# A change to a kernel

A Trainium2 kernel in Tile. Each change is traced through the code before it is run; then its result is given, and at the end why.

## The inputs

From the reference program:

~~~python
D_MODEL = 1024
BATCH = 1
SEQ = 256
DEPTH = 2
HEAD_DIM = 64
N_DIFF_HEADS = 4
DIFF_QK_WIDTH = N_DIFF_HEADS * 2 * HEAD_DIM
DIFF_V_WIDTH = N_DIFF_HEADS * 2 * HEAD_DIM
N_DIL_HEADS = 8
DIL_WIDTH = N_DIL_HEADS * HEAD_DIM
MIX_WIDTH = DIFF_V_WIDTH + DIL_WIDTH
PROJ_WIDTH = 2 * DIFF_QK_WIDTH + DIFF_V_WIDTH + 3 * DIL_WIDTH
DIL_PATTERNS = ((128, 1), (512, 4), (2048, 16))
Q_BLOCK = 128
D_FF = 2816
ROPE_THETA = 10000.0
EPS = 1e-6
SUBLN_EPS = 1e-5
LAMBDA_STD = 0.1
NEG_INF = -1e30
kernel_name = 'hybrid_diffattn_dilated_macaron'
_drawn_inputs = setup_inputs
def setup_inputs(seed: int = 0) -> dict:
    key = jax.random.key(seed)
    ks = jax.random.split(key, 24)
    f32 = jnp.float32
    def nrm(k, shape, scale):
        return jax.random.normal(k, shape, f32) * scale
    def gain(k, shape):
        return 1.0 + 0.02 * jax.random.normal(k, shape, f32)
    return {
        'x': jax.random.normal(ks[0], (BATCH, SEQ, D_MODEL), f32),
        'positions': jnp.arange(SEQ, dtype=jnp.int32),
        'ffn1_norm': gain(ks[1], (DEPTH, D_MODEL)),
        'ffn1_gate': nrm(ks[2], (DEPTH, D_MODEL, D_FF), D_MODEL ** -0.5),
        'ffn1_up': nrm(ks[3], (DEPTH, D_MODEL, D_FF), D_MODEL ** -0.5),
        'ffn1_down': nrm(ks[4], (DEPTH, D_FF, D_MODEL), D_FF ** -0.5),
        'mix_norm': gain(ks[5], (DEPTH, D_MODEL)),
        'w_in': nrm(ks[6], (DEPTH, D_MODEL, PROJ_WIDTH), D_MODEL ** -0.5),
        'lambda_q1': nrm(ks[7], (DEPTH, HEAD_DIM), LAMBDA_STD),
        'lambda_k1': nrm(ks[8], (DEPTH, HEAD_DIM), LAMBDA_STD),
        'lambda_q2': nrm(ks[9], (DEPTH, HEAD_DIM), LAMBDA_STD),
        'lambda_k2': nrm(ks[10], (DEPTH, HEAD_DIM), LAMBDA_STD),
        'subln_gain': gain(ks[11], (DEPTH, 2 * HEAD_DIM)),
        'dil_gain': gain(ks[12], (DEPTH, DIL_WIDTH)),
        'w_out': nrm(ks[13], (DEPTH, MIX_WIDTH, D_MODEL), MIX_WIDTH ** -0.5),
        'ffn2_norm': gain(ks[14], (DEPTH, D_MODEL)),
        'ffn2_gate': nrm(ks[15], (DEPTH, D_MODEL, D_FF), D_MODEL ** -0.5),
        'ffn2_up': nrm(ks[16], (DEPTH, D_MODEL, D_FF), D_MODEL ** -0.5),
        'ffn2_down': nrm(ks[17], (DEPTH, D_FF, D_MODEL), D_FF ** -0.5),
        'final_norm': gain(ks[18], (D_MODEL,)),
    }
def setup_inputs(seed=0):
    import zlib
    import numpy as np
    out = dict(_drawn_inputs(seed))
    spreads = {}
    factors = {'ffn1_norm': 4.203,
     'lambda_q2': 5.68,
     'subln_gain': 19.28,
     'dil_gain': 16.077,
     'ffn2_norm': 6.978,
     'final_norm': 8.395}
    for name, (base, spread) in spreads.items():
        noise = np.random.default_rng([zlib.crc32(name.encode()), seed]).standard_normal(out[name].shape)
        drawn = base * np.exp(spread * noise) if base else spread * noise
        out[name] = __import__('jax').numpy.asarray(drawn.astype(out[name].dtype))
    for name, factor in factors.items():
        out[name] = (out[name] * factor).astype(out[name].dtype)
    return out
~~~

## The kernel

This version passes the check below. Parts that the changes do not touch are left out, as marked.

~~~python
import math
from contextlib import ExitStack
import numpy as np
import concourse.bass as bass
import concourse.tile as tile
from concourse import mybir
from concourse.masks import make_identity
from concourse._compat import with_exitstack
F32 = mybir.dt.float32
F32R = mybir.dt.float32r
BF16 = mybir.dt.bfloat16
I32 = mybir.dt.int32
# ... lines 13 to 16 left out
P = 128
D = 1024
S = 256
DEPTH = 2
DFF = 2816
HD = 64
# ... lines 23 to 25 left out
KD = D // P
KF = DFF // P
NT = S // P
THETA = 10000.0
EPS = 1e-6
SUBLN_EPS = 1e-5
NEG = -1e30
# ... lines 33 to 39 stand in the diff
    parts, rest = [], 2.0 * math.pi
    for n in (9, 21, 33, 45):
        c = math.floor(rest * 2.0**n) / 2.0**n
        parts.append(c)
        rest -= c
    return parts
@with_exitstack
def trunk_kernel(ctx: ExitStack, tc: tile.TileContext, a: dict, out: bass.AP):
    nc = tc.nc
    V, A, T, G = nc.vector, nc.scalar, nc.tensor, nc.gpsimd
    cpool = ctx.enter_context(tc.tile_pool(name="cpool", bufs=1))
    wpool = ctx.enter_context(tc.tile_pool(name="wpool", bufs=1))
    spool = ctx.enter_context(tc.tile_pool(name="spool", bufs=2))
    big = ctx.enter_context(tc.tile_pool(name="big", bufs=1))
    pp = ctx.enter_context(tc.tile_pool(name="pp", bufs=1, space=PSUM))
    def acc(name):
        return pp.tile([P, 512], F32, tag="acc", name=name, bufs=4)
    def trb(name):
        return pp.tile([P, 512], F32, tag="tr", name=name, bufs=2)
    def scb(name):
        return pp.tile([P, 512], F32, tag="sc", name=name, bufs=2)
# ... lines 61 to 66 stand in the diff
    make_identity(nc, ident)
    xt = cpool.tile([P, NT, D], F32, tag="xt", name="xt")
    x = cpool.tile([P, KD, S], F32, tag="x", name="x")
    expo = cpool.tile([P, 4], F32, tag="expo", name="expo")
# ... lines 71 to 76 stand in the diff
    gains = cpool.tile([P, 6 * KD], F32, tag="gains", name="gains")
    stream = []
    for l in range(DEPTH):
        def ffn_w(gate, up, down, rows):
            for c in range(DFF // GU):
                for kh in range(2):
                    stream.append(("gu", (gate, up), l, c, kh))
            if rows:
                for kp in range(HK):
                    stream.append(("row", down, l, kp))
            else:
                for hf in range(2):
                    for k, n in DOWN:
                        stream.append(("half", down, l, hf, k, n))
        ffn_w("ffn1_gate", "ffn1_up", "ffn1_down", False)
        for c in (3, 4, 0, 1, 5, 2):
            for kh in range(2):
                stream.append(("col", "w_in", l, c, kh))
        for hf in range(2):
            for k in (4, 0):
                stream.append(("half", "w_out", l, hf, k, 4))
# ... lines 98 to 104 stand in the diff
        raw = wpool.tile([P, 2048], F32, tag="raw", name=f"raw{i}", bufs=3)
        n = 2048
        if s[0] == "gu":
            (gate, up), l, c, kh = s[1:]
# ... lines 109 to 114 stand in the diff
                        a[w][l, kh * 512 + k * P:kh * 512 + (k + nk) * P, c * GU:(c + 1) * GU].rearrange(
                            "(k p) c -> p k c", p=P),
                    )
        elif s[0] == "col":
            w, l, c, kh = s[1:]
            nc.sync.dma_start(
                raw.rearrange("p (k c) -> p k c", c=512),
                a[w][l, kh * 512:(kh + 1) * 512, c * 512:(c + 1) * 512].rearrange("(k p) c -> p k c", p=P),
            )
        elif s[0] == "half":
            w, l, hf, k, nk = s[1:]
            n = nk * 512
            nc.sync.dma_start(
                raw[:, :n].rearrange("p (k c) -> p k c", c=512),
                a[w][l, k * P:(k + nk) * P, hf * 512:(hf + 1) * 512].rearrange("(k p) c -> p k c", p=P),
            )
        else:
            w, l, kp = s[1:]
            nc.sync.dma_start(
                raw.rearrange("p (k c) -> p k c", c=D),
                a[w][l, kp * 256:(kp + 1) * 256, :].rearrange("(k p) c -> p k c", p=P),
            )
        raws.extend((raw[:, h * 1024:(h + 1) * 1024], f"{i}{h}") for h in range(n // 1024))
    def split_next():
        while not raws:
            load()
        raw, name = raws.pop(0)
        hi = wpool.tile([P, 1024], F32R, tag="hi", name=f"hi{name}", bufs=8)
        lo = wpool.tile([P, 1024], F32R, tag="lo", name=f"lo{name}", bufs=8)
        split.append((hi, lo))
        return (lambda: A.copy(hi, raw)), (lambda: V.tensor_sub(lo, raw, hi.bitcast(F32)))
    total = sum(s[5] // 2 if s[0] == "half" else 2 for s in stream)
    def take(n):
        while len(split) < state["taken"] + n:
            for f in split_next():
                f()
        state["taken"] += n
        return split[state["taken"] - n:state["taken"]]
    def free(n):
        state["freed"] += n
    def tick(n):
        got = []
        while len(got) < n and len(split) < min(state["freed"] + 8, total):
            got.append(split_next())
        return got
    def ticks(n):
        for one in tick(n):
            for f in one:
                f()
    def mm3(ps, xh, xl, wh, wl, start, stop):
        T.matmul(ps, xh, wh, start=start, stop=False)
        T.matmul(ps, xh, wl, start=False, stop=False)
        T.matmul(ps, xl, wh, start=False, stop=stop)
    def rstd_of(ss, n, eps, w, name):
        ms = spool.tile([P, 4], F32, tag="ms", name=f"ms_{name}", bufs=4)
        r = spool.tile([P, 4], F32, tag="rs", name=f"rs_{name}", bufs=4)
        V.tensor_scalar(ms[:, :w], ss[:, :w], 1.0 / n, eps, op0=ALU.mult, op1=ALU.add)
        G.tensor_tensor(r[:, :w], ms[:, :w], expo[:, :w], ALU.pow)
        return r
    def sumsq(src, n, name):
        ss = spool.tile([P, 4], F32, tag="ss", name=f"ss_{name}", bufs=4)
        junk = spool.tile([P, 512], BF16, tag="junk", name=f"junk_{name}", bufs=1)
        A.activation(junk[:, :n], src, AF.Square, accum_out=ss[:, 0:1])
        return ss
    class Normed:
        def __init__(self, gcol, name):
            self.gcol, self.name = gcol, name
            self.xs = [None] * KD
            self.r = self.row = self.sq = None
        def high(self, k, src):
            g = gains[:, self.gcol + k:self.gcol + k + 1]
            self.xs[k] = big.tile([P, 2, S], F32R, tag=f"xs{k}", name=f"xs{k}_{self.name}")
            A.activation(self.xs[k][:, 0], src, AF.Copy, scale=g)
        def low(self, k, src):
            g = gains[:, self.gcol + k:self.gcol + k + 1]
            xs = self.xs[k]
            V.scalar_tensor_tensor(xs[:, 1], src, g, xs[:, 0].bitcast(F32), op0=ALU.mult, op1=ALU.subtract)
        def square(self, k):
            if self.sq is None:
                self.sq = spool.tile([P, S], F32, tag="sq", name=f"sq_{self.name}", bufs=2)
                A.square(self.sq, x[:, k])
            else:
                one = spool.tile([P, S], F32, tag="sqk", name=f"sq{k}_{self.name}", bufs=2)
                A.square(one, x[:, k])
                G.tensor_add(self.sq, self.sq, one)
        def scale(self):
            if self.r is None:
                ps = trb(f"ssp_{self.name}")
                for t in range(NT):
                    T.matmul(ps[:, 2 * t:2 * t + 1], self.sq[:, t * P:(t + 1) * P], ones[:, 0:1], start=True, stop=True)
                self.r = rstd_of(ps.rearrange("p (t o) -> p t o", o=2)[:, 0:NT, 0], D, EPS, NT, self.name)
        def diag(self):
            self.dg = spool.tile([P, S], F32, tag="diag", name=f"diag_{self.name}", bufs=1)
            for t in range(NT):
                V.tensor_scalar(self.dg[:, t * P:(t + 1) * P], ident, self.r[:, t:t + 1], None, op0=ALU.mult)
        def scale_row(self):
            pr = trb(f"rowp_{self.name}")
            T.matmul(pr[:, :S], ones, self.dg, start=True, stop=True)
            self.row = spool.tile([P, S], F32, tag="row", name=f"row_{self.name}", bufs=2)
            A.copy(self.row, pr[:, :S])
    def mmw(ps, xs, wh, wl, start, stop):
        def low():
            T.matmul(ps[:, :S], wl, xs[:, 0], start=False, stop=False)
        def high():
            T.matmul(ps, wh, xs.rearrange("p j s -> p (j s)"), start=start, stop=stop)
# ... lines 220 to 226 stand in the diff
        def __init__(self, nm):
            self.nm, self.tiles, self.n = nm, [], 0
        def next(self):
            f = len(self.tiles)
            for tag, n in ROOMS:
                if f < n:
                    break
                f -= n
            if f == 0:
                self.cur = room(tag, [n, 2, S], F32R, f"h{tag}_{self.nm}")
            self.tiles.append(self.cur[:, f])
# ... lines 238 to 247 stand in the diff
        def finish(f, psg, psu):
            g = spool.tile([P, S], F32, tag="g", name=f"g{f}_{nm}", bufs=2)
            u = spool.tile([P, S], F32, tag="u", name=f"u{f}_{nm}", bufs=2)
            V.tensor_add(g, psg[:, :S], half_of(psg, f"g{f}_{nm}"))
# ... lines 252 to 262 stand in the diff
            hb = hid.next()
# ... lines 264 to 269 stand in the diff
            for i, (fi, j, ks) in enumerate(ORDERS["whole" if c else first]):
                f = 2 * c + fi
                if (fi, j) not in pss:
                    place = acc
                    if first == "first" and f == 2:
                        place = trb
# ... lines 276 to 299 stand in the diff
                meanwhile[c]()
# ... lines 301 to 307 stand in the diff
                w = take(len(ks) // 2)
                last = gi == len(groups) - 1
                for d in range(4):
                    for i, k in enumerate(ks):
                        hi, lo = w[i // 2]
# ... lines 313 to 347 stand in the diff
            for hf in range(2):
                ps = trb(f"xb{t}{hf}")
                for k in range(4):
                    T.transpose(ps[:, k * P:(k + 1) * P], x[:, hf * 4 + k, t * P:(t + 1) * P], ident)
                A.copy(xt[:, t, hf * 512:(hf + 1) * 512], ps)
    def last_down(hs, nx, gain):
        rh = spool.tile([P, NT], F32, tag="rh", name="rh", bufs=1)
        V.tensor_scalar(rh, nx.r[:, :NT], 0.5, None, op0=ALU.mult)
        accs = [acc(f"dn{n}_last") for n in range(4)] + [scb("dn4_last")]
        pieces = [[(accs[0], 0, 512), (accs[1], 512, 512)],
                  [(accs[2], 0, 512), (accs[3], 512, 256), (accs[4], 768, 256)]]
        for gi, kps in enumerate([(0,)] + [(k, k + 1) for k in range(1, HK, 2)]):
            w = take(2 * len(kps))
            end = kps[-1] == HK - 1
            for t in range(NT):
                tsl = slice(t * P, (t + 1) * P)
                ss = spool.tile([P, 4], F32, tag="ss", name=f"ss_fin{t}", bufs=4) if end else None
                for pi, (ps, c0, n) in enumerate(pieces[t]):
                    ps = ps[:, :n]
                    for i, (hi, lo) in enumerate(w):
                        k = 2 * kps[0] + i
                        mm3(ps, hs[k][:, 0, tsl], hs[k][:, 1, tsl], hi[:, c0:c0 + n], lo[:, c0:c0 + n], k == 0, k == KF - 1)
                    if end:
                        xs = xt[:, t, c0:c0 + n]
                        V.scalar_tensor_tensor(xs, ps, rh[:, t:t + 1], xs, op0=ALU.mult, op1=ALU.add)
                        junk = spool.tile([P, 512], BF16, tag="junk", name=f"junkf{t}{pi}", bufs=1)
                        A.activation(junk[:, :n], xs, AF.Square, accum_out=ss[:, pi:pi + 1])
                        V.tensor_mul(xs, xs, gain[c0 // 512][:, c0 % 512:c0 % 512 + n])
                if end:
                    V.reduce_sum(ss[:, 3:4], ss[:, 0:len(pieces[t])], axis=AX.X)
                    r = rstd_of(ss[:, 3:4], D, EPS, 1, f"fin{t}")
                    V.tensor_scalar(xt[:, t, 0:640], xt[:, t, 0:640], r[:, 0:1], None, op0=ALU.mult)
# ... lines 380 to 393 stand in the diff
        made = []
        def tmp(name):
            made.append(name)
            return rt[:, len(made) - 1]
# ... lines 398 to 434 stand in the diff
        for j in range(2):
            vq = spool.tile([P, HD], F32, tag="lamv", name=f"lamq{l}{j}", bufs=4)
            vk = spool.tile([P, HD], F32, tag="lamv", name=f"lamk{l}{j}", bufs=4)
            nc.sync.dma_start(vq, a[f"lambda_q{j + 1}"][l].partition_broadcast(P))
            nc.sync.dma_start(vk, a[f"lambda_k{j + 1}"][l].partition_broadcast(P))
            pr = spool.tile([P, HD], F32, tag="lamv", name=f"lamp{l}{j}", bufs=4)
            V.tensor_mul(pr, vq, vk)
            V.reduce_sum(d[:, j:j + 1], pr, axis=AX.X)
        e = spool.tile([P, 2], F32, tag="lame", name=f"lame{l}", bufs=2)
        A.activation(e, d, AF.Exp)
        neg = spool.tile([P, 1], F32, tag="lamn", name=f"lamn{l}", bufs=2)
        V.tensor_sub(neg, e[:, 1:2], e[:, 0:1])
        V.tensor_scalar(neg, neg, -lam_init, None, op0=ALU.add)
        return neg
    def mixer(l, nx, cs, consts, nxt):
        nm = f"m{l}"
        lam_init = 0.8 - 0.6 * math.exp(-0.3 * l)
        neglam = lam_of(l, lam_init)
        sg = spool.tile([P, 1], F32, tag="subg", name=f"subg{l}", bufs=2)
        nc.sync.dma_start(sg, a["subln_gain"][l].rearrange("(p o) -> p o", o=1))
        V.tensor_scalar(sg, sg, 1.0 - lam_init, None, op0=ALU.mult)
        dg = spool.tile([P, 512], F32, tag="dilg", name=f"dilg{l}", bufs=1)
        nc.sync.dma_start(dg, a["dil_gain"][l].partition_broadcast(P))
        csr = []
        def tables():
            nx.scale()
            for t in range(NT):
                ck = spool.tile([P, 2, 64], F32, tag=f"ck{t}", name=f"ck{t}_{nm}", bufs=1)
                cq = spool.tile([P, 2, 64], F32, tag=f"cq{t}", name=f"cq{t}_{nm}", bufs=1)
                V.tensor_scalar(ck, cs[:, t], nx.r[:, t:t + 1], None, op0=ALU.mult)
                V.tensor_scalar(cq, ck, HD ** -0.5, None, op0=ALU.mult)
                csr.append((cq, ck))
# ... lines 467 to 482 stand in the diff
            p4 = ps.rearrange("p (h j e) -> p h j e", j=2, e=32)
            ta = spool.tile([P, 8, 64], F32, tag="ra", name=f"ra{fam}{what}{t}_{nm}", bufs=2)
            tb = spool.tile([P, 8, 2, 32], F32, tag="rb", name=f"rb{fam}{what}{t}_{nm}", bufs=1)
            V.tensor_mul(ta, ps.rearrange("p (h e) -> p h e", e=64), c.unsqueeze(1).to_broadcast([P, 8, 64]))
            for j in range(2):
                V.tensor_mul(tb[:, :, j], p4[:, :, 1 - j],
                             s[:, j * 32:(j + 1) * 32].unsqueeze(1).to_broadcast([P, 8, 32]))
            V.tensor_add(ta, ta, tb.rearrange("p h j e -> p h (j e)"))
            def turn_qk():
                tp = trb(f"trq{fam}{what}{t}_{nm}")
# ... lines 493 to 495 left out
                dst = qT if what == "q" else kT
                if not qk[fam]:
                    qk[fam].append(room("A" if fam == "dil" else "D", [4, 4, P], F32, f"qk{fam}_{nm}"))
                o = qk[fam][0][:, 2 * (what == "k") + t]
                A.copy(o, tp.rearrange("p (k c) -> p k c", c=P))
                dst[fam, t] = o
            return turn_qk
        def value(fam, t, ps):
            r = nx.r[:, t:t + 1]
            if fam == "dil":
                v = room("GH"[t], [NH_DIL, HD + 1], F32, f"vdil{t}_{nm}")
                V.memset(v[:, :, HD:HD + 1], 1.0)
                A.activation(v[:, :, 0:HD], ps.rearrange("p (h e) -> p h e", e=HD), AF.Copy, scale=r)
            else:
                if t == 0:
                    v = late_room[0][:, 3].rearrange("p (h e) -> p h e", e=2 * HD)
                else:
                    v = room("F", [NH_DIFF, 2 * HD], F32, f"vdif{t}_{nm}")
                A.activation(v, ps.rearrange("p (h e) -> p h e", e=2 * HD), AF.Copy, scale=r)
            vs[fam, t] = v
        def scores(fam, t):
# ... lines 517 to 520 left out
            er = room("EB"[t], [4 // per * 2, per, nk], F32, f"ex{fam}{t}_{nm}")
            den = spool.tile([P, 8], F32, tag="den", name=f"den{fam}{t}_{nm}", bufs=4)
            for j in range(2):
                for g in range(4 // per):
                    ps = scb(f"sc{fam}{t}{j}{g}_{nm}")
# ... lines 526 to 532 left out
                    sm = spool.tile([P, per, nk], F32, tag="sm", name=f"sm{fam}{t}{j}{g}_{nm}", bufs=2)
                    V.tensor_add(sm, s3, mask[:, (2 - t - 1) * P:].unsqueeze(1).to_broadcast([P, per, nk]))
                    mx = spool.tile([P, 4], F32, tag="mx", name=f"mx{fam}{t}{j}{g}_{nm}", bufs=4)
                    V.tensor_reduce(mx[:, :per], sm, axis=AX.X, op=ALU.max, negate=True)
                    eb = er[:, j * (4 // per) + g]
                    for i in range(per):
                        h = 2 * (g * per + i) + j
                        ex[h] = eb[:, i]
                        A.activation(ex[h], sm[:, i], AF.Exp, bias=mx[:, i:i + 1],
                                     accum_out=den[:, h:h + 1] if fam == "dif" else None)
                    if fam == "dil":
                        V.tensor_mul(eb, eb, consts["mult"][:, (2 - t - 1) * P:].unsqueeze(1).to_broadcast([P, per, nk]))
# ... lines 545 to 556 left out
        def turn_p(fam, t):
# ... lines 558 to 566 left out
            for b in range(0, len(blocks), 4):
                tp = trb(f"trp{fam}{t}{b}_{nm}")
# ... lines 569 to 571 left out
                (A.copy if (b // 4) % 2 == 0 else V.tensor_copy)(o, tp.rearrange("p (k c) -> p k c", c=P))
                for i, (h, kt) in enumerate(blocks[b:b + 4]):
                    PT[fam, t, h, kt] = o[:, i]
        def attend_dif(t):
            ps = scb(f"avf{t}_{nm}")
            p3 = ps.rearrange("p (h e) -> p h e", e=2 * HD)
            for h in range(NH_DIFF):
                for kt in range(t + 1):
                    T.matmul(p3[:, h], PT["dif", t, 2 * h, kt], vs["dif", kt][:, h], start=kt == 0, stop=kt == t)
            rd = dens[t]
            ss = spool.tile([P, 4], F32, tag="ss", name=f"ssf{t}_{nm}", bufs=4)
            junk = spool.tile([P, 512], BF16, tag="junk", name=f"jf{t}_{nm}", bufs=1)
            for h in range(NH_DIFF):
                A.activation(junk[:, :P], p3[:, h], AF.Square, scale=rd[:, 0, h:h + 1], accum_out=ss[:, h:h + 1])
            r = rstd_of(ss, 2 * HD, SUBLN_EPS, 4, f"f{t}_{nm}")
            V.tensor_mul(r, r, rd[:, 0])
            o = spool.tile([P, NH_DIFF, 2 * HD], F32, tag="mo", name=f"mof{t}_{nm}", bufs=2)
            V.tensor_mul(o, p3, r.unsqueeze(2).to_broadcast([P, NH_DIFF, 2 * HD]))
            merge("dif", t, o.rearrange("p h e -> p (h e)"), sg)
        def attend_dil(t):
            o = spool.tile([P, NH_DIL, HD], F32, tag="mo", name=f"mol{t}_{nm}", bufs=2)
            rd = spool.tile([P, NH_DIL], F32, tag="rdl", name=f"rdl{t}_{nm}", bufs=2)
            for g in range(2):
                ps = scb(f"avl{t}{g}_{nm}")
                p3 = ps.rearrange("p (h e) -> p h e", e=P)
                for i in range(4):
                    h = 4 * g + i
                    for kt in range(t + 1):
                        T.matmul(p3[:, i, :HD + 1], PT["dil", t, h, kt], vs["dil", kt][:, h], start=kt == 0, stop=kt == t)
# ... lines 601 to 604 left out
            r = rstd_of(sumsq(of, 512, f"l{t}_{nm}"), 512, EPS, 1, f"l{t}_{nm}")
            V.scalar_tensor_tensor(of, of, r[:, 0:1], dg, op0=ALU.mult, op1=ALU.mult)
            merge("dil", t, of, None)
        def merge(fam, t, o, gain):
            tp = trb(f"trm{fam}{t}_{nm}")
# ... lines 610 to 613 left out
            if t == 0:
                mrg[fam] = room("D" if fam == "dil" else "B", [4, 2, S], F32R, f"mg{fam}_{nm}")
            mh, ml = mrg[fam][:, :, 0, tsl], mrg[fam][:, :, 1, tsl]
            if gain is None:
                A.copy(mh, t3)
                V.tensor_sub(ml, t3, mh.bitcast(F32))
            else:
                A.activation(mh, t3, AF.Copy, scale=gain[:, 0:1])
                V.scalar_tensor_tensor(ml, t3, gain[:, 0:1], mh.bitcast(F32), op0=ALU.mult, op1=ALU.subtract)
# ... lines 623 to 630 stand in the diff
                    later = []
                    for j in jobs:
                        j()
                    jobs = []
                    if what == "v":
                        value(fam, t, ps)
                    else:
                        jobs.append(rope(fam, what, t, ps))
                if what != "v":
                    if what == "k":
                        jobs.append(lambda fam=fam, t=t: (scores(fam, t), later.append(lambda: turn_p(fam, t))))
                if fam == "dil" and what == "v" and t == 1:
                    jobs.append(lambda: attend_dil(0))
                if fam == "dif" and what == "v":
                    if t == 0:
                        jobs.append(lambda: attend_dil(1))
                if t == 1:
                    free(4)
                ticks(2)
        with hot():
            for j in later + jobs:
# ... lines 652 to 694 stand in the diff
                    junk = spool.tile([P, 512], BF16, tag="junk", name=f"junk_in{t}{hf}", bufs=1)
                    A.activation(junk, xt[:, t, hf * 512:(hf + 1) * 512], AF.Square,
# ... lines 697 to 730 stand in the diff
def _constants():
    inv = np.float32(1.0) / (np.float32(THETA) ** (np.arange(0, HD, 2, dtype=np.float32) / np.float32(HD)))
    d = np.arange(P)[:, None] + P - np.arange(2 * P)[None, :]
    mult = np.zeros((P, 2 * P), np.float32)
    for window, dilation in DIL_PATTERNS:
        mult += (d >= 0) & (d <= window) & (d % dilation == 0)
    return {
        "inv": inv.astype(np.float32),
        "mask_dil": np.where(mult > 0, 0.0, NEG).astype(np.float32),
        "mask_dif": np.where(d >= 0, 0.0, NEG).astype(np.float32),
        "mult": mult,
    }
def kernel(**inputs):
# ... lines 744 to 748 left out
    for name, arr in {**given, **_constants()}.items():
# ... lines 750 to 757 left out
~~~

## The check

Each version is built for the chip and then run in the instruction-level simulator with its race detector on. The run must end, and the outputs must be finite and agree with the reference within bounds. A version can fail by a data race, a semaphore race, a deadlock, NaN or inf, wrong values, a read of memory that it has not written, or a refusal by the build. The simulator fills memory that was never written with NaN and refuses most reads of bytes that still belong to an earlier tile. Tile gives a tile its slot at its first write; tiles of one tag take their slots in the order in which the code first writes them, while other ready work may be reordered; a deadlock over slots is found when the kernel is built. The race detector takes semaphore waits and drains, with what follows from them, as order. Queue order serves between TensorE's matmuls and transposes, except in the row-tile case below; on another engine it does not order a compute instruction's write after an earlier compute instruction's read, whatever the distance. It also counts as data races, when nothing orders them, two engines on one PSUM bank and 32-partition quadrant, reads included; two matmuls from different row tiles of one tiling mode into one bank and quadrant; and two Pool instructions in which different Q7 cores both read or both write the same 16 partitions, the cores being counted from each operand's start partition. A wait on an engine's compute instruction covers its earlier compute instructions. Most reads of SBUF or PSUM bytes last written under another tensor's name are refused, padding included.

## Change 1, to the kernel above

~~~diff
--- before.py
+++ after.py
@@ -33,7 +33,7 @@
 DIL_PATTERNS = ((128, 1), (512, 4), (2048, 16))
 MAGIC = float(1.5 * 2**23)
 GU = 256
-ROOMS = (("A", 4), ("C", 4), ("E", 2), ("F", 2), ("G", 1), ("H", 1), ("B", 4), ("D", 4))
+ROOMS = (("A", 4), ("C", 4), ("F", 2), ("G", 1), ("H", 1), ("B", 4), ("D", 4), ("E", 2))
 HK = KF // 2
 DOWN = [(0, 2)] + [(k, 4) for k in range(2, KF, 4)]
 def _two_pi_parts():
@@ -61,6 +61,13 @@
     def room(tag, shape, dt, name):
         return big.tile([P, *shape], dt, tag=f"room{tag}", name=name)
     ORDERED = {mybir.EngineType.PE, mybir.EngineType.DVE, mybir.EngineType.Activation}
+    region = []
+    def ordered(on):
+        if on:
+            region.append(tc.manual_schedule(engines=ORDERED))
+            region[-1].__enter__()
+        else:
+            region.pop().__exit__(None, None, None)
     def hot(n=400):
         return tc.high_priority(offset=n)
     ident = cpool.tile([P, P], F32, tag="ident", name="ident")
@@ -71,6 +78,7 @@
     V.memset(expo, -0.5)
     ones = cpool.tile([P, P], F32, tag="ones", name="ones")
     V.memset(ones, 1.0)
+    A.copy(ones[:, 0:1], ones[:, 0:1])
     norms = cpool.tile([6 * KD, P], F32, tag="norms", name="norms")
     for i, n in enumerate(("ffn1_norm", "mix_norm", "ffn2_norm")):
         nc.scalar.dma_start(norms[i * 2 * KD:(i + 1) * 2 * KD, :], a[n].rearrange("l (k p) -> (l k) p", p=P))
@@ -98,7 +106,7 @@
         ffn_w("ffn2_gate", "ffn2_up", "ffn2_down", l == DEPTH - 1)
     split, raws = [], []
     state = {"loaded": 0, "taken": 0, "freed": 0}
-    def load():
+    def load(between=None):
         i = state["loaded"]
         state["loaded"] += 1
         s = stream[i]
@@ -109,6 +117,8 @@
             r3 = raw.rearrange("p (k c) -> p k c", c=512)
             nk = 2 if i < 2 else 4
             for k in range(0, 4, nk):
+                if k and between:
+                    between()
                 for j, w in enumerate((gate, up)):
                     nc.sync.dma_start(
                         r3[:, k:k + nk, j * GU:(j + 1) * GU],
@@ -220,7 +230,7 @@
         for f in ((high, low) if start else (low, high)):
             f()
     def half_of(ps, name):
-        o = spool.tile([P, S], F32, tag="half", name=f"half_{name}", bufs=3)
+        o = spool.tile([P, S], F32, tag="half", name=f"half_{name}", bufs=4)
         A.copy(o, ps[:, S:])
         return o
     class Hidden:
@@ -238,10 +248,13 @@
             return self.tiles[-1]
     ORDERS = {
         "whole": [(fi, j, range(KD)) for fi in range(2) for j in range(2)],
-        "late": [(0, 0, range(KD - 1)), (0, 1, range(KD - 1)), (0, 0, range(KD - 1, KD)), (0, 1, range(KD - 1, KD)),
-                 (1, 0, range(KD)), (1, 1, range(KD))],
+        "late": [(fi, j, range(k, k + 4)) for k in (0, 4) for fi in range(2) for j in range(2)],
         "first": [(fi, j, range(k, k + 2)) for k in range(0, KD, 2) for fi in range(2) for j in range(2)],
     }
+    chores = []
+    def chore(n):
+        for _ in range(min(n, len(chores))):
+            chores.pop(0)()
     def up(nx, nm, first, before=None, meanwhile=None):
         hid = Hidden(nm)
         after = []
@@ -252,11 +265,13 @@
             V.tensor_add(u, psu[:, :S], half_of(psu, f"u{f}_{nm}"))
             V.tensor_mul(g, g, nx.row)
             todo = tick(2)
+            chore(2)
             if todo:
                 todo[0][0]()
             A.activation(g, g, AF.Silu)
             if todo:
                 todo[0][1]()
+            chore(2)
             V.tensor_mul(u, u, g)
             if len(todo) > 1:
                 todo[1][0]()
@@ -264,6 +279,7 @@
             A.copy(hb[:, 0], u)
             if len(todo) > 1:
                 todo[1][1]()
+            chore(2)
             V.tensor_sub(hb[:, 1], u, hb[:, 0].bitcast(F32))
         for c in range(DFF // GU):
             w, pss = [], {}
@@ -276,24 +292,29 @@
                     elif (KF - 1 - f) % 3 == 0 and not (first == "first" and f == 0):
                         place = scb
                     pss[fi, j] = place(f"{'gu'[j]}{f}_{nm}")
+                if before and c == 0:
+                    before(i)
                 for k in ks:
-                    if before and c == 0 and (fi, j) == (0, 0):
-                        before(k)
                     if len(w) <= k // 2:
                         w.extend(take(1))
                     hi, lo = w[k // 2]
                     c0 = (k % 2) * 512 + j * GU + fi * P
                     mmw(pss[fi, j], nx.xs[k], hi[:, c0:c0 + P], lo[:, c0:c0 + P], k == 0, k == KD - 1)
-                if c == 0 and fi == 1 and j == 0 and ks[-1] == KD - 1:
+                if ks[-1] != KD - 1:
+                    continue
+                if c == 0 and fi == 1 and j == 0:
+                    nx.scale()
+                if c == 1 and fi == 0 and j == 0:
                     nx.diag()
                     nx.scale_row()
-                if c == 0 and fi == 0 and j == 1 and ks[-1] == KD - 1:
-                    nx.scale()
-                    ticks(2)
-                if j == 1 and ks[-1] == KD - 1:
+                if j == 1:
+                    if f == 0:
+                        ticks(4)
                     after.append((f, pss[fi, 0], pss[fi, 1]))
-                    if len(after) > 1 or f == 1:
-                        finish(*after.pop(0))
+                    if f > 1:
+                        for _ in range(1 if f == 2 else 2):
+                            if len(after) > 1:
+                                finish(*after.pop(0))
                     if fi == 1:
                         free(4)
             if meanwhile and c in meanwhile:
@@ -301,7 +322,6 @@
         finish(*after.pop(0))
         return hid.tiles
     def back(groups, src, nm, evac, nxt):
-        rest = []
         for hf in range(2):
             accs = [(acc, acc, acc, acc, scb, scb, trb, trb)[hf * 4 + d](f"{nm}{hf}{d}") for d in range(4)]
             for gi, ks in enumerate(groups):
@@ -313,35 +333,37 @@
                         c0 = (i % 2) * 512 + d * P
                         mmw(accs[d], src(k), hi[:, c0:c0 + P], lo[:, c0:c0 + P],
                             gi == 0 and i == 0, last and i == len(ks) - 1)
+                if last:
+                    items = [(hf * 4 + d, accs[d]) for d in range(4)]
+                    if hf == 0:
+                        ticks(2)
+                    chain(items, evac, nxt)
+                else:
+                    ticks(3 if len(groups) == 2 else 2)
                 free(len(ks) // 2)
-                if last:
-                    for d in range(4):
-                        rest.append((hf * 4 + d, accs[d]))
-                    if hf == 1:
-                        chain(rest, evac, nxt)
-                else:
-                    if rest:
-                        chain(rest[:2], evac, nxt)
-                        rest = rest[2:]
-                        ticks(1)
-                    else:
-                        ticks(2)
     def chain(items, evac, nxt):
-        prev = None
-        for dt, ps in items:
-            evac(dt, ps)
-            nxt.high(dt, x[:, dt])
-            if prev is not None:
-                nxt.low(prev, x[:, prev])
+        prev = []
+        for p in range(0, len(items), 2):
+            pair = items[p:p + 2]
+            evac(pair)
+            for dt in prev:
+                nxt.square(dt)
+            prev = [dt for dt, _ in pair]
+            for dt in prev:
+                nxt.high(dt, x[:, dt])
+            for dt in prev:
+                nxt.low(dt, x[:, dt])
+        for dt in prev:
             nxt.square(dt)
-            prev = dt
-        nxt.low(prev, x[:, prev])
     def down(hs, nx, nm, nxt):
-        def evac(dt, ps):
-            o = half_of(ps, f"d{dt}_{nm}")
-            V.tensor_add(o, ps[:, :S], o)
-            V.scalar_tensor_tensor(o, o, 0.5, nx.row, op0=ALU.mult, op1=ALU.mult)
-            V.tensor_add(x[:, dt], x[:, dt], o)
+        def evac(pair):
+            os = [half_of(ps, f"d{dt}_{nm}") for dt, ps in pair]
+            for o, (dt, ps) in zip(os, pair):
+                V.tensor_add(o, ps[:, :S], o)
+            for o, (dt, ps) in zip(os, pair):
+                V.scalar_tensor_tensor(o, o, 0.5, nx.row, op0=ALU.mult, op1=ALU.mult)
+            for o, (dt, ps) in zip(os, pair):
+                V.tensor_add(x[:, dt], x[:, dt], o)
         back([range(k, k + n) for k, n in DOWN], lambda k: hs[k], f"dn{nm}", evac, nxt)
     def turned_back():
         for t in range(NT):
@@ -380,14 +402,15 @@
                     A.activation(xt[:, t, 640:], xt[:, t, 640:], AF.Copy, scale=r[:, 0:1])
                     nc.sync.dma_start(out[0, t * P:(t + 1) * P, 0:640], xt[:, t, 0:640])
                     nc.scalar.dma_start(out[0, t * P:(t + 1) * P, 640:], xt[:, t, 640:])
-                    if t == 1:
-                        free(len(w))
-                        ticks(2)
+                ticks(2)
+            free(len(w))
     def rope_tables():
+        def later(f, *args, **kw):
+            chores.append(lambda: f(*args, **kw))
         pi = cpool.tile([P, NT], I32, tag="pi", name="pi")
         nc.sync.dma_start(pi, a["positions"].rearrange("(t p) -> p t", p=P))
         pf = cpool.tile([P, NT], F32, tag="pf", name="pf")
-        V.tensor_copy(pf, pi)
+        later(V.tensor_copy, pf, pi)
         inv = cpool.tile([P, HD // 2], F32, tag="inv", name="inv")
         nc.sync.dma_start(inv, a["inv"].partition_broadcast(P))
         rt = room("E", [5, NT * 2, 32], F32, "rt")
@@ -398,37 +421,37 @@
         ang = tmp("ang")
         for t in range(NT):
             for j in range(2):
-                V.tensor_scalar(ang[:, t * 2 + j], inv, pf[:, t:t + 1], None, op0=ALU.mult)
+                later(V.tensor_scalar, ang[:, t * 2 + j], inv, pf[:, t:t + 1], None, op0=ALU.mult)
         n = tmp("rn")
         for t in range(NT):
             for j in range(2):
-                V.tensor_scalar(n[:, t * 2 + j], ang[:, t * 2 + j], 1.0 / (2 * math.pi), 0.25 if j == 0 else 0.0,
+                later(V.tensor_scalar, n[:, t * 2 + j], ang[:, t * 2 + j], 1.0 / (2 * math.pi), 0.25 if j == 0 else 0.0,
                                 op0=ALU.mult, op1=ALU.add)
-        V.tensor_scalar(n, n, MAGIC, -MAGIC, op0=ALU.add, op1=ALU.add)
+        later(V.tensor_scalar, n, n, MAGIC, -MAGIC, op0=ALU.add, op1=ALU.add)
         nh = tmp("rnh")
-        V.tensor_scalar(nh, n, 1.0 / 4096, MAGIC, op0=ALU.mult, op1=ALU.add)
-        V.tensor_scalar(nh, nh, -MAGIC, None, op0=ALU.add)
+        later(V.tensor_scalar, nh, n, 1.0 / 4096, MAGIC, op0=ALU.mult, op1=ALU.add)
+        later(V.tensor_scalar, nh, nh, -MAGIC, None, op0=ALU.add)
         nl = tmp("rnl")
-        V.scalar_tensor_tensor(nl, nh, -4096.0, n, op0=ALU.mult, op1=ALU.add)
+        later(V.scalar_tensor_tensor, nl, nh, -4096.0, n, op0=ALU.mult, op1=ALU.add)
         for c in _two_pi_parts():
-            V.scalar_tensor_tensor(ang, nh, -4096.0 * c, ang, op0=ALU.mult, op1=ALU.add)
-            V.scalar_tensor_tensor(ang, nl, -c, ang, op0=ALU.mult, op1=ALU.add)
+            later(V.scalar_tensor_tensor, ang, nh, -4096.0 * c, ang, op0=ALU.mult, op1=ALU.add)
+            later(V.scalar_tensor_tensor, ang, nl, -c, ang, op0=ALU.mult, op1=ALU.add)
         for t in range(NT):
-            V.tensor_scalar(ang[:, t * 2], ang[:, t * 2], 0.5 * math.pi, None, op0=ALU.add)
-        V.tensor_scalar(n, ang, 1.0 / (2 * math.pi), MAGIC, op0=ALU.mult, op1=ALU.add)
-        V.tensor_scalar(n, n, -MAGIC, None, op0=ALU.add)
+            later(V.tensor_scalar, ang[:, t * 2], ang[:, t * 2], 0.5 * math.pi, None, op0=ALU.add)
+        later(V.tensor_scalar, n, ang, 1.0 / (2 * math.pi), MAGIC, op0=ALU.mult, op1=ALU.add)
+        later(V.tensor_scalar, n, n, -MAGIC, None, op0=ALU.add)
         two = np.float32(2 * math.pi)
-        V.scalar_tensor_tensor(ang, n, -float(two), ang, op0=ALU.mult, op1=ALU.add)
-        V.scalar_tensor_tensor(ang, n, -(2 * math.pi - float(two)), ang, op0=ALU.mult, op1=ALU.add)
-        V.tensor_scalar(ang, ang, 3.1415925, -3.1415925, op0=ALU.min, op1=ALU.max)
+        later(V.scalar_tensor_tensor, ang, n, -float(two), ang, op0=ALU.mult, op1=ALU.add)
+        later(V.scalar_tensor_tensor, ang, n, -(2 * math.pi - float(two)), ang, op0=ALU.mult, op1=ALU.add)
+        later(V.tensor_scalar, ang, ang, 3.1415925, -3.1415925, op0=ALU.min, op1=ALU.max)
         cs = cpool.tile([P, NT, 2, 64], F32, tag="cs", name="cs")
         tr = tmp("trig")
-        A.activation(tr, ang, AF.Sin)
+        later(A.activation, tr, ang, AF.Sin)
         for t in range(NT):
             for hf in range(2):
-                V.tensor_copy(cs[:, t, 0, hf * 32:(hf + 1) * 32], tr[:, t * 2])
-            V.tensor_scalar(cs[:, t, 1, 0:32], tr[:, t * 2 + 1], -1.0, None, op0=ALU.mult)
-            V.tensor_copy(cs[:, t, 1, 32:64], tr[:, t * 2 + 1])
+                later(V.tensor_copy, cs[:, t, 0, hf * 32:(hf + 1) * 32], tr[:, t * 2])
+            later(V.tensor_scalar, cs[:, t, 1, 0:32], tr[:, t * 2 + 1], -1.0, None, op0=ALU.mult)
+            later(V.tensor_copy, cs[:, t, 1, 32:64], tr[:, t * 2 + 1])
         return cs
     def lam_of(l, lam_init):
         d = spool.tile([P, 2], F32, tag="lamd", name=f"lamd{l}", bufs=2)
@@ -467,16 +490,13 @@
         qT, kT, vs, es, dens, PT, mrg = {}, {}, {}, {}, {}, {}, {}
         qk = {"dil": [], "dif": []}
         late_room = []
-        def project(fam, what, t, w):
-            ps = acc(f"pj{fam}{what}{t}_{nm}")
+        def project(fam, what, t, w, ps=None, ks=range(KD)):
+            ps = ps or acc(f"pj{fam}{what}{t}_{nm}")
             tsl = slice(t * P, (t + 1) * P)
-            for k in range(KD):
+            for k in ks:
                 hi, lo = w[k // 2]
                 sl = slice((k % 2) * 512, (k % 2 + 1) * 512)
                 mm3(ps, nx.xs[k][:, 0, tsl], nx.xs[k][:, 1, tsl], hi[:, sl], lo[:, sl], k == 0, k == KD - 1)
-            if not csr:
-                with hot():
-                    tables()
             return ps
         def rope(fam, what, t, ps):
             c, s = (csr[t][0 if what == "q" else 1][:, j] for j in range(2))
@@ -623,8 +643,13 @@
         jobs, later = [], []
         for fam, what in (("dil", "q"), ("dil", "k"), ("dif", "q"), ("dif", "k"), ("dil", "v"), ("dif", "v")):
             w = take(4)
+            begun = [None] * NT
+            if not csr:
+                begun = [project(fam, what, t, w, None, range(4)) for t in range(NT)]
+                with hot():
+                    tables()
             for t in range(NT):
-                ps = project(fam, what, t, w)
+                ps = project(fam, what, t, w, begun[t], range(4 if begun[t] else 0, KD))
                 with hot():
                     for j in later:
                         j()
@@ -652,43 +677,43 @@
                 j()
             attend_dif(0)
             attend_dif(1)
-        def evac(dt, ps):
-            o = half_of(ps, f"w{dt}_{nm}")
-            V.tensor_add(x[:, dt], ps[:, :S], x[:, dt])
-            V.tensor_add(x[:, dt], x[:, dt], o)
-        with tc.manual_schedule(engines=ORDERED):
-            back((range(4, 8), range(4)), lambda k: mrg["dif" if k < 4 else "dil"][:, k % 4], f"wo{nm}", evac, nxt)
-    for t in range(NT):
-        nc.sync.dma_start(xt[:, t, 0:512], a["x"][0, t * P:(t + 1) * P, 0:512])
+        def evac(pair):
+            os = [half_of(ps, f"w{dt}_{nm}") for dt, ps in pair]
+            for dt, ps in pair:
+                V.tensor_add(x[:, dt], ps[:, :S], x[:, dt])
+            for o, (dt, ps) in zip(os, pair):
+                V.tensor_add(x[:, dt], x[:, dt], o)
+        ordered(True)
+        back((range(4, 8), range(4)), lambda k: mrg["dif" if k < 4 else "dil"][:, k % 4], f"wo{nm}", evac, nxt)
+    def load_x(c0, c1):
+        for t in range(NT):
+            nc.sync.dma_start(xt[:, t, c0:c1], a["x"][0, t * P:(t + 1) * P, c0:c1])
+    load_x(0, 256)
     gp = trb("gainp")
     T.transpose(gp[:, :6 * KD], norms, ident[:6 * KD, :6 * KD])
     A.copy(gains, gp[:, :6 * KD])
-    load()
-    for t in range(NT):
-        nc.sync.dma_start(xt[:, t, 512:], a["x"][0, t * P:(t + 1) * P, 512:])
+    load(lambda: load_x(256, 512))
+    load_x(512, 1024)
     load()
     load()
     nx = Normed(0, "in")
     xin = {}
-    def x_in(k):
-        if k % 2:
-            return
+    def x_in(i):
+        for k in {0: (0, 2), 2: (4,), 4: (6,)}.get(i, ()):
+            x_turn(k)
+    def x_turn(k):
         ps = xin[k] = (trb if k % 4 == 2 else scb)(f"xin{k}")
         for j in range(2):
             for t in range(NT):
                 T.transpose(ps[:, j * S + t * P:j * S + (t + 1) * P], xt[:, t, (k + j) * P:(k + j + 1) * P], ident)
         for j in range(2):
             nx.high(k + j, ps[:, j * S:(j + 1) * S])
-        take_one = split_next() if len(split) <= k // 2 else None
-        if take_one:
-            take_one[0]()
+        todo = split_next()
+        todo[0]()
         for j in range(2):
             nx.low(k + j, ps[:, j * S:(j + 1) * S])
-        if take_one:
-            take_one[1]()
-        if k == KD - 2:
-            for q in range(0, KD, 2):
-                V.tensor_copy(x[:, q:q + 2], xin[q].rearrange("p (j s) -> p j s", s=S))
+        todo[1]()
+        if k == 4:
             ss = spool.tile([P, 4], F32, tag="ss", name="ss_in", bufs=4)
             for t in range(NT):
                 for hf in range(2):
@@ -697,34 +722,37 @@
                                  accum_out=ss[:, 2 * hf + t:2 * hf + t + 1])
             V.tensor_add(ss[:, 0:NT], ss[:, 0:NT], ss[:, NT:])
             nx.r = rstd_of(ss, D, EPS, NT, "in")
+        if k == KD - 2:
+            for q in range(0, KD, 2):
+                (A.copy if q % 4 else V.tensor_copy)(x[:, q:q + 2], xin[q].rearrange("p (j s) -> p j s", s=S))
     cs, consts, gain = [], {}, None
     def rope_consts():
         cs.append(rope_tables())
         for name, w in (("mask_dil", 256), ("mask_dif", 256), ("mult", 256)):
             consts[name] = cpool.tile([P, w], F32, tag=name, name=name)
             nc.sync.dma_start(consts[name], a[name])
+    ordered(True)
     for l in range(DEPTH):
-        with tc.manual_schedule(engines=ORDERED):
-            hs = up(nx, f"f{l}", "late" if l else "first", None if l else x_in, None if l else {2: rope_consts})
-            nxt = Normed((2 + l) * KD, f"m{l}")
-            down(hs, nx, f"f{l}", nxt)
+        hs = up(nx, f"f{l}", "late" if l else "first", None if l else x_in, None if l else {2: rope_consts})
+        nxt = Normed((2 + l) * KD, f"m{l}")
+        down(hs, nx, f"f{l}", nxt)
+        ordered(False)
         nx, nxt = nxt, Normed((4 + l) * KD, f"s{l}")
         mixer(l, nx, cs[0], consts, nxt)
         nx = nxt
         if l + 1 < DEPTH:
-            with tc.manual_schedule(engines=ORDERED):
-                hs = up(nx, f"s{l}", "late")
-                nxt = Normed((l + 1) * KD, f"f{l + 1}")
-                down(hs, nx, f"s{l}", nxt)
+            hs = up(nx, f"s{l}", "late")
+            nxt = Normed((l + 1) * KD, f"f{l + 1}")
+            down(hs, nx, f"s{l}", nxt)
             nx = nxt
         else:
             gain = []
             for hf in range(2):
                 gain.append(spool.tile([P, 512], F32, tag="ra", name=f"gain{hf}", bufs=2))
                 nc.sync.dma_start(gain[hf], a["final_norm"][hf * 512:(hf + 1) * 512].partition_broadcast(P))
-            with tc.manual_schedule(engines=ORDERED):
-                hs = up(nx, f"s{l}", "late", None, {3: turned_back})
-                last_down(hs, nx, gain)
+            hs = up(nx, f"s{l}", "late", None, {3: turned_back})
+            last_down(hs, nx, gain)
+    ordered(False)
 _INS = ['x', 'positions', 'ffn1_norm', 'ffn1_gate', 'ffn1_up', 'ffn1_down', 'mix_norm', 'w_in', 'lambda_q1',
         'lambda_k1', 'lambda_q2', 'lambda_k2', 'subln_gain', 'dil_gain', 'w_out', 'ffn2_norm', 'ffn2_gate',
         'ffn2_up', 'ffn2_down', 'final_norm']
~~~

### Trace

1. The hunks in order.
 - `ROOMS` moves E from third to last place.
 - `ordered()` opens and closes manual scheduling over PE, DVE and ACT.
 - `A.copy` rewrites one column of `ones` onto itself.
 - `load(between)` slips x DMAs between the weight DMAs.
 - `half` goes from 3 to 4 buffers.
 - "late" is reordered, and `chores` plus `chore(2)` are added in `finish`.
 - `before(i)` runs per order entry; `scale`, `diag` and `scale_row` move; `finish` lags further behind.
 - `back` and `chain` evacuate per half, in pairs.
 - `last_down` ticks after each t and frees after both.
 - `rope_tables` defers its compute.
 - `project` can run in two k ranges.
 - `x_in` becomes `x_turn`; part of the x copy goes to ACT.
 - The main loop uses paired regions.

2. Are regions balanced? The stack opens before the loop and closes after the first `down`. The mixer opens it before `back`. For l=0 it stays open through the s0 FFN and the l=1 first FFN, closes, and reopens in mixer 1. The last `ordered(False)` pops that one. No pop meets an empty list.

3. Inside a region, PE, DVE and ACT keep program order. A slot deadlock therefore needs a tile whose first write precedes, in the code, the last use of the tile it must displace. Hidden rooms are now A 0-3, C 4-7, F 8-9, G 10, H 11, B 12-15, D 16-19, E 20-21.

4. Can `rt` in room E still be in use when hidden 20 takes E? The deferred calls count: pf 1, ang 4, n 4, magic 1, nh 2, nl 1, parts 8, shift 2, n 2, two 2, clamp 1, Sin 1, cs 8; 37 in all. `rope_consts` runs after c=2. Finish calls then follow at f=6 (finish 5), f=7 and so on, six chores each: 36 after f=11, and the last during finish(11) at f=12. Hidden 20 is asked for at f=21. All `rt` uses, and all `cs` writes before the mixer, are emitted in time. Arguments are bound when `later` is called, so the loop variable `c` is not captured late. Five `tmp` planes match `rt`'s five.

5. The `finish` lag. f=0 and f=1 only append; f=2 makes three and finishes 0; f=3 finishes 1 and 2; from f=4 each step finishes f-1. At f=21 finish(20) leaves one, taken by the final pop. `nx.row` is made at c=1 after (0,0), before finish(0) reads it.

6. PSUM in the first `up`. f0 and f1 take four acc. xin0 and xin4 take sc; gainp, xin2 and xin6 take tr, with gainp released by `A.copy(gains, ...)`. f2 uses tr, f3 sc, f4 and f5 acc. f4 needs f0's banks: finish(0) came at f=2. f5 needs f1's: finish(1) at f=3. f6 in sc needs f3's: finish(3) at f=4.

7. The tr tag needs care: its first writes now run g2, rowp, u2, because `scale_row` sits between g2 and u2. Does u2 wait on g2, which is released only by finish(2), after u2? xin2 and xin6 are both released by the copy in `x_turn(6)`, so g2 and rowp get the two slots. rowp ends with `A.copy(self.row, pr[:, :S])`, which depends on diag and `nx.r` only, and its slot returns to the free pool. u2 takes that one. Only a fixed rotation of slots would pair u2 with g2; Tile allocates from a pool of free slots at first write. This closes, as the thinnest margin.

8. "late": f0 in sc, f1 and f2 in acc (four), f3 in sc after finish(0), f4 after finish(1). rowp and ssp use tr, free since the previous `chain`. Entry i=0 takes two weight pairs for k 0-3 and i=4 two more; the start flag is at k=0 and the stop at k=7 in each bank. `nx.scale()` runs at (1,0)'s end, after `chain` has squared all eight columns.

9. `x_turn`: i=0 makes xs 0-3, i=2 xs 4-5, i=4 xs 6-7; the matmuls reach k=4 at i=8 and k=6 at i=12. xt columns 0-255, 256-511 and 512-1023 are all loaded by DMAs placed before. The squares at k=4 read all of xt, and the later DMA waits are Tile's. `nx.r` is set before diag. Four splits match four `take(1)`; `ticks(4)` brings split to 8, the limit at freed=0. The final x copies put ACT on xin2 and xin6 and DVE on xin0 and xin4, in different banks.

10. `hi`/`lo` slots: `tick` admits index below freed+8, and every `free` follows the matmuls it covers, in `back`, `up` and `last_down`. `take` takes at most four per group, and the displaced entries were consumed in earlier groups.

11. `chain` and `evac`: each pair uses two `half` tiles; x is updated, then `high` on ACT, then `low` on DVE. xs slots 0-3 are rewritten after hf=0, but their old readers, the `up` or `project` matmuls, precede `back`. ACT's half copy and DVE's add touch one bank; Tile's same-bank tracking serialises engines, which the Trainium skill (PSUM) requires. hf=1 uses sc and tr, free by then.

12. `project`: k 0-3 for both t into two acc banks, then `tables()` in a tr bank, then k 4-7 without start. The Trainium skill (PSUM) says a first-flagged matmul clears bits only in its own bank, so ssp does not disturb the partial sums. `ps or acc(...)` relies on a tile being truthy; no printed line makes it otherwise.

13. Space. Rooms 45,120 plus xs 16,384; wpool 90,112; cpool about 22,368; the visible spool about 36,344 with `half` at 4,096. Total about 210,328 bytes. The Trainium skill (SBUF) leaves about 208 KiB, 212,992. Some 2.6 KB remain for padding and small tiles in omitted lines, so the added 1,024 bytes fit as far as the printed lines show.

14. `A.copy(ones[:, 0:1], ...)` is in-place with equal values, after the memset. `last_down` only moves ticks and free; its 22 halves are still taken in order.

15. Nothing printed fails. The riskiest new access is u2's first write into tr, closed by the `A.copy` of rowp releasing a slot. Should it not close, the build would report a deadlock; the forecast is a pass.

Verdict before the run: it passes the check (chance of passing: 82 in 100).

### Result

The version passed the check.

## Why change 1 passed

A near version deadlocked:

~~~text
DeadlockException: Deadlock detected!
Tile dilg1_7002 (needed by I-7003, InstDMACopy from kernel.py::480) is waiting for a slot of tag 'dilg' of pool 'spool' (bufs=1); all of that tag's slots are held by dilg0_2108.
Tile hE_f0_794 (needed by I-795, InstTensorCopy from kernel.py::279) is waiting for a slot of tag 'roomE' of pool 'big' (bufs=1); all of that tag's slots are held by rt_535.
Tile raw15_1031 (needed by I-1032, InstDMACopy from kernel.py::123) is waiting for a slot of tag 'raw' of pool 'wpool' (bufs=3); all of that tag's slots are held by raw12_843, raw13_907, raw14_972.
[cut]
~~~

From that version to this one:

~~~diff
--- before.py
+++ after.py
@@ -34,5 +34,5 @@
 MAGIC = float(1.5 * 2**23)
 GU = 256
-ROOMS = (("A", 4), ("C", 4), ("E", 2), ("F", 2), ("G", 1), ("H", 1), ("B", 4), ("D", 4))
+ROOMS = (("A", 4), ("C", 4), ("F", 2), ("G", 1), ("H", 1), ("B", 4), ("D", 4), ("E", 2))
 HK = KF // 2
 DOWN = [(0, 2)] + [(k, 4) for k in range(2, KF, 4)]
~~~

The place that could most easily break is room `E`. `rt = room("E", ...)` now holds its slot until the 37 calls queued by `later` have been emitted. `{2: rope_consts}` queues them after f=5, and each `finish` emits six, two of them after `A.copy(hb[:, 0], u)`.

The near version has `("E", 2)` third, so `hE_f0` is hidden 8, first written in `finish(8)`. By then 3 × 6 + 4 = 22 chores are emitted. The other 15, which still use `rt`, come later in the code, and the region is scheduled by hand in program order. So the ACT copy waits for `rt` to release, and `rt` waits for chores behind that copy. The message names exactly this: `hE_f0_794` waits for `roomE`, held by `rt_535`. The `raw` and `dilg` waits are likely its consequences.

With `("E", 2)` last, `E` serves hidden 20, and the 37th chore is emitted in `finish(11)`. The kernel before the change kept `E` third safely, because its table work was emitted at once.

The rule, from the code and the message: in a region kept in program order, a `bufs=1` slot must see its last use emitted before the next tile's first write, if that use would otherwise stand behind that write on the same engine or behind work that waits for it. The deadlock is found at build, so nothing reaches a chip. The pass is a simulator's; a chip was not run.

The trace in hindsight. Step 4 decided it: 37 chores, 36 after `finish(10)`, the last in `finish(11)`, against `E` wanted at f=21. Recounted, these hold, and the near version confirms the same hazard at hidden 8. Step 15 named u2's write into tr as the riskiest access; the pass settles that tr order, and the near message shows `roomE` as the place where one line makes the difference. The pass also settles the space left in step 13, whose sum of 210,328 bytes recounts correctly but rested partly on left-out lines (the size of `sm`, the score rooms).

To carry over. When work is deferred into a queue drained a few calls at a time inside a region kept in program order, count the calls emitted before the next tile of each single-slot tag is first written, and compare that with the last deferred use of the tile holding the slot.
